# A change to a kernel

A Trainium2 kernel in Tile. Each change is traced through the code before it is run; then its result is given, and at the end why.

## The reference

~~~python
import numpy as np
def setup_inputs():
    B, S, N, D = (16, 4096, 2048, 512)
    return {'x': np.random.randn(B, S, D).astype(np.float32), 'indices': np.sort(np.stack([np.random.choice(S, N, replace=False) for _ in range(B)]), axis=1).astype(np.int64), 'w': np.random.randn(D, D).astype(np.float32)}
def reference(x, indices, w):
    B, S, D = x.shape
    N = indices.shape[1]
    b_idx = np.arange(B)[:, None]
    gathered = x[b_idx, indices, :].copy()
    cs = np.cumsum(gathered, axis=1)
    return np.matmul(cs, w).astype(np.float32)
import numpy as _np_drawn
_drawn = setup_inputs
def setup_inputs():
    _np_drawn.random.seed(137565180)
    return _drawn()
~~~

## The kernel

This version passes the check below.

~~~python
from contextlib import ExitStack
import concourse.bass as bass
import concourse.tile as tile
from concourse import bass_utils, mybir
from concourse._compat import with_exitstack
P = 128
FP32 = mybir.dt.float32
FP16 = mybir.dt.float16
U32 = mybir.dt.uint32
class Lane:
    def __init__(self, eng):
        self.eng = eng
        self.seen = {}
    def need(self, sem, value):
        if value > 0 and self.seen.get(sem.num, 0) < value:
            self.eng.wait_ge(sem, value)
            self.seen[sem.num] = value
@with_exitstack
def kernel_body(
    ctx: ExitStack,
    tc: tile.TileContext,
    x: bass.AP,
    indices: bass.AP,
    w: bass.AP,
    out: bass.AP,
):
    nc = tc.nc
    B, S, D = x.shape
    N = indices.shape[1]
    R = 2
    Q = P // R
    DC = D // P
    NT = N // P
    T = B * NT
    G = T // R
    GB = NT // R
    KI = T // P
    FIRST = R
    NG = 16
    NH = 4
    NA = 4
    NB = 2
    NC = 4
    NO = 8
    LOOP = 4
    AH = 2
    assert D == 512 and N % (R * P) == 0 and T % P == 0
    x_flat = x.rearrange("b s d -> (b s) d")
    const = ctx.enter_context(tc.tile_pool(name="const", bufs=1))
    ps = ctx.enter_context(tc.tile_pool(name="ps", bufs=1, space=bass.MemoryType.PSUM))
    idx_first = const.tile([P, FIRST, 2], U32)
    idx64 = const.tile([P, KI, 2 * P], U32)
    idxf = const.tile([P, KI, P], FP32)
    idxg = const.tile([P, KI, P], U32)
    w32 = const.tile([P, DC, D], FP32)
    w16 = const.tile([P, DC, D], FP16)
    ut = const.tile([P, R, Q], FP16)
    ident = const.tile([P, P], FP32)
    g32 = [const.tile([P, R, D], FP32, name=f"g32_{i}") for i in range(NG // R)]
    g16 = [const.tile([P, R, D], FP16, name=f"g16_{i}") for i in range(NH)]
    cst = [const.tile([P, DC, R, P], FP16, name=f"cst{i}") for i in range(NC)]
    ob = [const.tile([P, R, D], FP32, name=f"ob{i}") for i in range(NO)]
    pa = [ps.tile([P, DC, R, Q], FP32, name=f"pa{i}") for i in range(NA)]
    pb = [ps.tile([P, R, D], FP32, name=f"pb{i}") for i in range(NB)]
    ctx.enter_context(tc.tile_critical(no_gpsimd_drain=True))
    def sem(name):
        return tc.alloc_semaphore(name)
    s_first, s_w, s_ut, s_wc, s_if, s_pt, s_prep = (
        sem(f"s_{n}") for n in ("first", "w", "ut", "wc", "if", "pt", "prep")
    )
    s_idx = [sem(f"s_idx{k}") for k in range(KI)]
    s_g = [sem(f"s_g{i}") for i in range(NG)]
    s_o = [sem(f"s_o{i}") for i in range(NO)]
    s_c = sem("s_c")
    s_a = sem("s_a")
    s_d = sem("s_d")
    s_b = sem("s_b")
    s_e = sem("s_e")
    pool, pe, dve, act, sp = (
        Lane(e) for e in (nc.gpsimd, nc.tensor, nc.vector, nc.scalar, nc.sync)
    )
    def gather(t):
        g, r = divmod(t, R)
        pool.need(s_c, g + 1 - NG // R)
        if t < FIRST:
            pool.need(s_first, 16)
            ap = idx_first[:, t, 0:1]
        else:
            pool.need(s_prep, t // P + 1)
            ap = idxg[:, t // P, t % P : t % P + 1]
        nc.gpsimd.indirect_dma_start(
            out=g32[g % (NG // R)][:, r, :],
            out_offset=None,
            in_=x_flat,
            in_offset=bass.IndirectOffsetOnAxis(ap=ap, axis=0),
            element_offset=(t // NT) * S * D,
        ).then_inc(s_g[t % NG], 16)
    def cast(g):
        for t in range(R * g, R * g + R):
            act.need(s_g[t % NG], 16 * (t // NG + 1))
        act.need(s_a, R * (g - NH + 1))
        nc.scalar.copy(out=g16[g % NH][:], in_=g32[g % (NG // R)][:]).then_inc(s_c, 1)
    def sums(t, first=0):
        g, r = divmod(t, R)
        if isinstance(first, int):
            pe.need(s_c, g + 1)
            pe.need(s_ut, 4)
            pe.need(s_d, t - NA + 1)
        elif r == 0:
            nc.tensor.wait_ge(s_c, first + (g + 1))
        for c in range(DC):
            mm = nc.tensor.matmul(
                out=pa[t % NA][:, c],
                lhsT=g16[g % NH][:, r, c * P : (c + 1) * P],
                rhs=ut[:],
                start=(c == 0),
                stop=(c == DC - 1),
            )
        mm.then_inc(s_a, 1)
    def carry(t):
        g, r = divmod(t, R)
        dve.need(s_b, R * (g - NC + 1))
        dve.need(s_a, t + 1)
        dst = cst[g % NC][:, :, :, r * Q : (r + 1) * Q]
        if t % NT == 0:
            nc.vector.tensor_copy(out=dst, in_=pa[t % NA][:]).then_inc(s_d, 1)
            return
        e = (r - 1) % R
        last = cst[(t - 1) // R % NC][:, :, R - 1, e * Q + Q - 1 : e * Q + Q]
        dve.need(s_d, t)
        nc.vector.tensor_tensor(
            out=dst,
            in0=pa[t % NA][:],
            in1=last.unsqueeze(2).broadcast_to([P, DC, R, Q]),
            op=mybir.AluOpType.add,
        ).then_inc(s_d, 1)
    def project(g, j, first=0):
        if isinstance(first, int):
            pe.need(s_wc, 1)
            pe.need(s_d, R * (g + 1))
            pe.need(s_e, g - NB + 1)
        elif j == 0:
            nc.tensor.wait_ge(s_d, R * first + R * (g + 1))
            nc.tensor.wait_ge(s_e, first + (g - NB + 1))
        for c in range(DC):
            mm = nc.tensor.matmul(
                out=pb[g % NB][:, j],
                lhsT=cst[g % NC][:, c, j, :],
                rhs=w16[:, c, :],
                start=(c == 0),
                stop=(c == DC - 1),
            )
        mm.then_inc(s_b, 1)
    def drain(g):
        act.need(s_o[g % NO], 16 * (g // NO))
        act.need(s_b, R * (g + 1))
        nc.scalar.copy(out=ob[g % NO][:], in_=pb[g % NB][:]).then_inc(s_e, 1)
    def store(g):
        b, h = divmod(g, GB)
        dst = out[b, h * R * P : (h + 1) * R * P, :].rearrange("(p j) d -> p j d", j=R)
        sp.need(s_e, g + 1)
        nc.sync.dma_start(out=dst, in_=ob[g % NO][:]).then_inc(s_o[g % NO], 16)
    with nc.allow_non_contiguous_dma(reason="a few indices, one per partition"):
        nc.sync.dma_start(
            out=idx_first[:],
            in_=indices[0, 0 : FIRST * P].bitcast(U32).rearrange("(t p w) -> p t w", p=P, w=2),
        ).then_inc(s_first, 16)
    idx_rows = indices.bitcast(U32).rearrange("b (t q) -> (b t) q", q=2 * P)
    for k in range(KI):
        nc.sync.dma_start(
            out=idx64[:, k, :], in_=idx_rows[k * P : (k + 1) * P, :]
        ).then_inc(s_idx[k], 16)
    nc.sync.dma_start(out=w32[:], in_=w.rearrange("(c p) d -> p c d", p=P)).then_inc(s_w, 16)
    for g in range(G):
        store(g)
    for g in range(G - NO, G):
        sp.need(s_o[g % NO], 16 * (g // NO + 1))
    nc.gpsimd.memset(ident[:], 1.0).then_inc(s_ut, 1)
    nc.gpsimd.memset(ut[:], 1.0).then_inc(s_ut, 1)
    pool.need(s_ut, 2)
    nc.gpsimd.affine_select(
        out=ident[:],
        in_=ident[:],
        compare_op=mybir.AluOpType.is_equal,
        fill=0.0,
        base=0,
        pattern=[[-1, P]],
        channel_multiplier=1,
    ).then_inc(s_ut, 1)
    nc.gpsimd.affine_select(
        out=ut[:],
        in_=ut[:],
        compare_op=mybir.AluOpType.is_ge,
        fill=0.0,
        base=0,
        pattern=[[1, R], [R, Q]],
        channel_multiplier=-1,
    ).then_inc(s_ut, 1)
    for t in range(T):
        gather(t)
    nc.gpsimd.drain()
    for k in range(KI):
        dve.need(s_idx[k], 16)
        nc.vector.tensor_copy(out=idxf[:, k, :], in_=idx64[:, k, 0::2]).then_inc(s_if, 1)
    for k in range(KI):
        pe.need(s_ut, 3)
        pe.need(s_if, k + 1)
        nc.tensor.transpose(
            out=pb[k % NB][:, 0, :P], in_=idxf[:, k, :], identity=ident[:]
        ).then_inc(s_pt, 1)
    for k in range(KI):
        dve.need(s_pt, k + 1)
        nc.vector.tensor_copy(out=idxg[:, k, :], in_=pb[k % NB][:, 0, :P]).then_inc(s_prep, 1)
    for t in range(T):
        carry(t)
    def step(g, first=0):
        for j in range(R):
            project(g, j, first)
            if not isinstance(first, int) or g + AH < G:
                sums(R * (g + AH) + j, first)
    for t in range(R * AH):
        sums(t)
    pe.need(s_prep, KI)
    for g in range(LOOP):
        step(g)
    with nc.tensor.Fori(LOOP, G - LOOP, LOOP) as first:
        for g in range(LOOP):
            step(g, first)
    for g in range(G - LOOP, G):
        step(g)
    cast(0)
    act.need(s_w, 16)
    nc.scalar.copy(out=w16[:], in_=w32[:]).then_inc(s_wc, 1)
    for g in range(1, AH + 1):
        cast(g)
    for g in range(G):
        if g + AH + 1 < G:
            cast(g + AH + 1)
        drain(g)
_INS = ['x', 'indices', 'w']
_OUTS = [((16, 2048, 512), 'float32')]
def kernel(**inputs):
    import numpy as _np
    import concourse.bacc as _bacc
    import concourse.tile as _tile
    from concourse import mybir as _mybir
    from concourse.bass_utils import run_bass_kernel_spmd as _run
    nc = _bacc.Bacc("TRN2", target_bir_lowering=False, num_devices=1)
    arrays, args = {}, []
    for name in _INS:
        a = _np.ascontiguousarray(inputs[name])
        if a.dtype.kind in "iu":
            a = a.astype(_np.int64)
        arrays[f"in_{name}_dram"] = a
        args.append(nc.dram_tensor(f"in_{name}_dram", a.shape, _mybir.dt.from_np(a.dtype), kind="ExternalInput").ap())
    for i, (shape, dtype) in enumerate(_OUTS):
        dt = _mybir.dt.from_np(_np.dtype(dtype))
        args.append(nc.dram_tensor(f"out_{i}_dram", shape, dt, kind="ExternalOutput").ap())
    with _tile.TileContext(nc) as tc:
        kernel_body(tc, *args)
    r = _run(nc, [arrays], core_ids=[0])
    got = tuple(r.results[0][f"out_{i}_dram"] for i in range(len(_OUTS)))
    return got[0]
~~~

## The check

Each version is built for the chip and then run in the instruction-level simulator with its race detector on. The run must end, and the outputs must be finite and agree with the reference within bounds. A version can fail by a data race, a semaphore race, a deadlock, NaN or inf, wrong values, a read of memory that it has not written, or a refusal by the build. The simulator fills memory that was never written with NaN and refuses most reads of bytes that still belong to an earlier tile. Tile gives a tile its slot at its first write; tiles of one tag take their slots in the order in which the code first writes them, while other ready work may be reordered; a deadlock over slots is found when the kernel is built. The race detector takes semaphore waits and drains, with what follows from them, as order. Queue order serves between TensorE's matmuls and transposes, except in the row-tile case below; on another engine it does not order a compute instruction's write after an earlier compute instruction's read, whatever the distance. It also counts as data races, when nothing orders them, two engines on one PSUM bank and 32-partition quadrant, reads included; two matmuls from different row tiles of one tiling mode into one bank and quadrant; and two Pool instructions in which different Q7 cores both read or both write the same 16 partitions, the cores being counted from each operand's start partition. A wait on an engine's compute instruction covers its earlier compute instructions. Most reads of SBUF or PSUM bytes last written under another tensor's name are refused, padding included.

## Change 1, to the kernel above

~~~diff
--- before.py
+++ after.py
@@ -35,7 +35,7 @@
     G = T // R
     GB = NT // R
     KI = T // P
-    FIRST = R
+    FIRST = 2 * R
     NG = 16
     NH = 4
     NA = 4
@@ -56,6 +56,8 @@
     w16 = const.tile([P, DC, D], FP16)
     ut = const.tile([P, R, Q], FP16)
     ident = const.tile([P, P], FP32)
+    zeros = const.tile([P, D], FP16)
+    spare = const.tile([P, 1], FP16)
     g32 = [const.tile([P, R, D], FP32, name=f"g32_{i}") for i in range(NG // R)]
     g16 = [const.tile([P, R, D], FP16, name=f"g16_{i}") for i in range(NH)]
     cst = [const.tile([P, DC, R, P], FP16, name=f"cst{i}") for i in range(NC)]
@@ -65,10 +67,14 @@
     ctx.enter_context(tc.tile_critical(no_gpsimd_drain=True))
     def sem(name):
         return tc.alloc_semaphore(name)
-    s_first, s_w, s_ut, s_wc, s_if, s_pt, s_prep = (
-        sem(f"s_{n}") for n in ("first", "w", "ut", "wc", "if", "pt", "prep")
+    s_z, s_ut, s_wc, s_if, s_pt, s_prep, s_c0, s_c1 = (
+        sem(f"s_{n}") for n in ("z", "ut", "wc", "if", "pt", "prep", "c0", "c1")
     )
+    s_first = [sem(f"s_first{k}") for k in range(2)]
+    s_w = [sem(f"s_w{c}") for c in range(DC)]
     s_idx = [sem(f"s_idx{k}") for k in range(KI)]
+    s_el = [sem(f"s_el{j}") for j in range(R)]
+    s_ol = [sem(f"s_ol{j}") for j in range(R)]
     s_g = [sem(f"s_g{i}") for i in range(NG)]
     s_o = [sem(f"s_o{i}") for i in range(NO)]
     s_c = sem("s_c")
@@ -81,9 +87,11 @@
     )
     def gather(t):
         g, r = divmod(t, R)
-        pool.need(s_c, g + 1 - NG // R)
+        if g >= NG // R:
+            pool.need(s_c0, R)
+            pool.need(s_c, g - NG // R)
         if t < FIRST:
-            pool.need(s_first, 16)
+            pool.need(s_first[g], 16)
             ap = idx_first[:, t, 0:1]
         else:
             pool.need(s_prep, t // P + 1)
@@ -100,14 +108,22 @@
             act.need(s_g[t % NG], 16 * (t // NG + 1))
         act.need(s_a, R * (g - NH + 1))
         nc.scalar.copy(out=g16[g % NH][:], in_=g32[g % (NG // R)][:]).then_inc(s_c, 1)
+    def cast_tile(t, done):
+        g, r = divmod(t, R)
+        act.need(s_g[t % NG], 16 * (t // NG + 1))
+        act.need(s_a, R * (g - NH + 1))
+        nc.scalar.copy(out=g16[g % NH][:, r], in_=g32[g % (NG // R)][:, r]).then_inc(done, 1)
     def sums(t, first=0):
         g, r = divmod(t, R)
         if isinstance(first, int):
-            pe.need(s_c, g + 1)
+            if g in (0, G - 1):
+                pe.need(s_c1 if g else s_c0, r + 1)
+            else:
+                pe.need(s_c, g)
             pe.need(s_ut, 4)
             pe.need(s_d, t - NA + 1)
         elif r == 0:
-            nc.tensor.wait_ge(s_c, first + (g + 1))
+            nc.tensor.wait_ge(s_c, first + g)
         for c in range(DC):
             mm = nc.tensor.matmul(
                 out=pa[t % NA][:, c],
@@ -136,7 +152,7 @@
         ).then_inc(s_d, 1)
     def project(g, j, first=0):
         if isinstance(first, int):
-            pe.need(s_wc, 1)
+            pe.need(s_wc, DC)
             pe.need(s_d, R * (g + 1))
             pe.need(s_e, g - NB + 1)
         elif j == 0:
@@ -160,21 +176,40 @@
         dst = out[b, h * R * P : (h + 1) * R * P, :].rearrange("(p j) d -> p j d", j=R)
         sp.need(s_e, g + 1)
         nc.sync.dma_start(out=dst, in_=ob[g % NO][:]).then_inc(s_o[g % NO], 16)
+    def drain_last(j, lane, copy):
+        g = G - 1
+        lane.need(s_o[g % NO], 16 * (g // NO))
+        lane.need(s_b, R * g + j + 1)
+        copy(out=ob[g % NO][:, j], in_=pb[g % NB][:, j]).then_inc(s_el[j], 1)
+    def store_last():
+        b, h = divmod(G - 1, GB)
+        dst = out[b, h * R * P : (h + 1) * R * P, :].rearrange("(p j) d -> p j d", j=R)
+        for j in range(R):
+            sp.need(s_el[j], 1)
+            nc.sync.dma_start(out=dst[:, j], in_=ob[(G - 1) % NO][:, j]).then_inc(s_ol[j], 16)
     with nc.allow_non_contiguous_dma(reason="a few indices, one per partition"):
-        nc.sync.dma_start(
-            out=idx_first[:],
-            in_=indices[0, 0 : FIRST * P].bitcast(U32).rearrange("(t p w) -> p t w", p=P, w=2),
-        ).then_inc(s_first, 16)
+        for k, eng in enumerate((nc.sync, nc.scalar)):
+            t = k * R
+            eng.dma_start(
+                out=idx_first[:, t : t + R, :],
+                in_=indices[0, t * P : (t + R) * P]
+                .bitcast(U32)
+                .rearrange("(t p w) -> p t w", p=P, w=2),
+            ).then_inc(s_first[k], 16)
     idx_rows = indices.bitcast(U32).rearrange("b (t q) -> (b t) q", q=2 * P)
     for k in range(KI):
         nc.sync.dma_start(
             out=idx64[:, k, :], in_=idx_rows[k * P : (k + 1) * P, :]
         ).then_inc(s_idx[k], 16)
-    nc.sync.dma_start(out=w32[:], in_=w.rearrange("(c p) d -> p c d", p=P)).then_inc(s_w, 16)
-    for g in range(G):
+    for c in range(DC):
+        nc.sync.dma_start(out=w32[:, c, :], in_=w[c * P : (c + 1) * P, :]).then_inc(s_w[c], 16)
+    for g in range(G - 1):
         store(g)
-    for g in range(G - NO, G):
+    store_last()
+    for g in range(G - NO, G - 1):
         sp.need(s_o[g % NO], 16 * (g // NO + 1))
+    for j in range(R):
+        sp.need(s_ol[j], 16)
     nc.gpsimd.memset(ident[:], 1.0).then_inc(s_ut, 1)
     nc.gpsimd.memset(ut[:], 1.0).then_inc(s_ut, 1)
     pool.need(s_ut, 2)
@@ -199,44 +234,78 @@
     for t in range(T):
         gather(t)
     nc.gpsimd.drain()
+    def busy(n):
+        pe.need(s_z, 1)
+        for _ in range(n):
+            nc.tensor.matmul(
+                out=pb[NB - 1][:, R - 1], lhsT=zeros[:, :P], rhs=zeros[:], start=True, stop=True
+            )
+    nc.vector.memset(zeros[:], 0.0).then_inc(s_z, 1)
     for k in range(KI):
         dve.need(s_idx[k], 16)
         nc.vector.tensor_copy(out=idxf[:, k, :], in_=idx64[:, k, 0::2]).then_inc(s_if, 1)
+    busy(9)
     for k in range(KI):
         pe.need(s_ut, 3)
         pe.need(s_if, k + 1)
         nc.tensor.transpose(
             out=pb[k % NB][:, 0, :P], in_=idxf[:, k, :], identity=ident[:]
         ).then_inc(s_pt, 1)
+    busy(10)
     for k in range(KI):
         dve.need(s_pt, k + 1)
         nc.vector.tensor_copy(out=idxg[:, k, :], in_=pb[k % NB][:, 0, :P]).then_inc(s_prep, 1)
+    for c in range(DC // 2, DC):
+        dve.need(s_w[c], 16)
+        nc.vector.tensor_copy(out=w16[:, c, :], in_=w32[:, c, :]).then_inc(s_wc, 1)
     for t in range(T):
         carry(t)
+    drain_last(0, dve, nc.vector.tensor_copy)
     def step(g, first=0):
         for j in range(R):
             project(g, j, first)
             if not isinstance(first, int) or g + AH < G:
                 sums(R * (g + AH) + j, first)
-    for t in range(R * AH):
+    for t in range(R):
         sums(t)
     pe.need(s_prep, KI)
-    for g in range(LOOP):
+    for j in range(R):
+        project(0, j)
+        sums(R + j)
+    for t in range(2 * R, R * (AH + 1)):
+        sums(t)
+    for g in range(1, LOOP):
         step(g)
     with nc.tensor.Fori(LOOP, G - LOOP, LOOP) as first:
         for g in range(LOOP):
             step(g, first)
-    for g in range(G - LOOP, G):
+    for g in range(G - LOOP, G - AH - 1):
         step(g)
-    cast(0)
-    act.need(s_w, 16)
-    nc.scalar.copy(out=w16[:], in_=w32[:]).then_inc(s_wc, 1)
+    project(G - 3, 0)
+    project(G - 3, 1)
+    sums(T - 2)
+    project(G - 2, 0)
+    sums(T - 1)
+    project(G - 2, 1)
+    project(G - 1, 0)
+    project(G - 1, 1)
+    act.need(s_z, 1)
+    nc.scalar.copy(out=spare[:], in_=zeros[:, :1])
+    for c in range(DC // 2):
+        act.need(s_w[c], 16)
+        nc.scalar.copy(out=w16[:, c, :], in_=w32[:, c, :]).then_inc(s_wc, 1)
+    for t in range(R):
+        cast_tile(t, s_c0)
     for g in range(1, AH + 1):
         cast(g)
-    for g in range(G):
-        if g + AH + 1 < G:
+    for g in range(G - 1):
+        if g + AH + 1 < G - 1:
             cast(g + AH + 1)
+        elif g + AH + 1 == G - 1:
+            for t in range(T - R, T):
+                cast_tile(t, s_c1)
         drain(g)
+    drain_last(1, act, nc.scalar.copy)
 _INS = ['x', 'indices', 'w']
 _OUTS = [((16, 2048, 512), 'float32')]
 def kernel(**inputs):
~~~

### Trace

1. The hunks, in order.
 - `FIRST` becomes 4, so `idx_first` is [P,4,2].
 - New SBUF tiles: `zeros` [P,512] fp16 (1024 B) and `spare` [P,1].
 - Semaphores: `s_first`, `s_w` become lists; `s_z`, `s_c0`, `s_c1`, `s_el`, `s_ol` are new.
 - `gather` waits on `s_c0`, then `s_c >= g-8`. `cast_tile` is new.
 - `sums` waits shift by one on `s_c`, with groups 0 and 127 on `s_c0`/`s_c1`.
 - `project` waits `s_wc >= 4`.
 - `drain_last`/`store_last` split group 127 over DVE, ACT and two stores.
 - Loads of `idx_first` go over SP and ACT; `w32` comes in four chunks.
 - `busy(9)` and `busy(10)` write `pb[1][:,1]`. DVE converts w16 chunks 2 and 3, ACT chunks 0 and 1.
 - PE head and tail are reordered; the ACT head is reordered and its tail split.

2. Constants: T=256, G=128, NT=16, KI=2, eight g32 slots, four g16, four pa (one bank each), two pb (two banks each). PSUM holds 4+4 = 8 banks, unchanged. SBUF is near 100 KB, so the added kilobyte is harmless.

3. Index load. Chunk k writes `idx_first[:, 2k:2k+2, :]` from indices 256k to 256k+255. Gathers 0,1 wait `s_first[0] >= 16`; gathers 2,3 have g=1 and wait `s_first[1] >= 16`. The bytes are 0-15 and 16-31 per partition, disjoint. Gather 4 waits `s_prep >= 1` and reads `idxg[:,0,4:5]`. Every index has its writer awaited.

4. Does the shifted `s_c` still count correctly? `cast(g)` now runs for g=1..126, so `s_c` equals g after cast g. Gather g=8 reuses slot 0: `pool.need(s_c0, R)` covers both tile casts. Gather g=9 wants cast 1: `s_c >= 1`. Gather g=127 wants cast 119: `s_c >= 119`. Each such cast waited for the same `s_g` semaphore's previous increment, so two gathers never share one in flight.

5. `sums`. t=0 waits `s_c0 >= 1` and reads only `g16[0][:,0]`; t=1 waits 2. t=2 waits `s_c >= 1`, cast 1. Inside the loop, first=4..120, local groups 2..5, the wait is `first + g`: group 6 wants 6, group 125 wants 125. Then t=252 wants 126, the final value of `s_c`. t=254,255 want `s_c1` 1 and 2. No count exceeds its supply.

6. `cast_tile`. For t=254 it waits `s_g[14] >= 256` and `s_a >= 248`, which is sums through t=247, group 123, the last user of g16 slot 3. Tile 255 has the same guard with `s_g[15]`. The write after the PE read is ordered.

7. PE head: busy 9, transposes, busy 10, sums 0,1, `s_prep >= 2`, project(0,0), sums 2, project(0,1), sums 3,4,5, step(1). Tiles stay ascending, so `s_a` and `s_b` still number them. sums 4 waits `s_d >= 1`, sums 5 `s_d >= 2`; project(0,0) waits `s_d >= 2`. Step(1) does sums 6,7, step(3) sums 10,11, and the loop begins at group 6. Nothing is skipped or doubled.

8. Could the head deadlock? DVE runs memset, idxf copies, idxg copies, two w16 chunks, then carries. Those need only SP loads, Pool's `s_ut` and the transposes. ACT runs its two w16 chunks, tile casts 0,1, casts 1,2,3, then `drain(0)` at `s_b >= 2`. project(0,1) stands behind sums 2, which needs cast 1, issued earlier. sums 8 wants cast 4, on ACT before `drain(1)`, and project(2,0) wants only `drain(0)`. No cycle closes.

9. `busy` on PSUM. It waits `s_z >= 1`, writes 512 fp32 columns, exactly the second bank of pb1. The idxg copies read `pb[k][:,0,:P]`, the first banks. The next user is project(1,1), also PE, with `start`; the Trainium skill states that matmuls start and complete in program order. Its zeros are cleared from significance by that start. `drain(1)` reads after `s_b >= 4`. No second engine meets this bank early.

10. w16. `s_wc` receives two increments from ACT and two from DVE; the sole wait is for 4, the total, so interleaving does not matter. `w[c*P:(c+1)*P,:]` matches the old "(c p)" layout. `spare` is written once from `zeros[:, :1]` after `s_z` and never read.

11. PE tail: step(124) does project 124 and sums 252,253; then project(125,0), project(125,1), sums 254, project(126,0), sums 255, project(126,1), project(127,0/1). sums 254 and 255 wait `s_d` 251 and 252. ACT at g=124 runs both tile casts before `drain(124)`, needing `s_b >= 250`. `drain(125)` needs 252, supplied before sums 254. Project(127,0) needs `s_d >= 256` and `s_e >= 126`, from `drain(125)`. Progress holds to the end.

12. Is the split last drain a bank conflict? DVE waits `s_b >= 255` and reads the first bank of pb1 while PE may write the second; ACT waits 256 and reads the second. They are separate banks. The Trainium skill ties collisions to the same bank and quadrant. The earlier ACT read by `drain(125)` precedes through `s_e`, PE and `s_b`. PSUM reads are legal for both engines.

13. `ob[7]`: both lanes wait `s_o[7] >= 240`, fifteen stores (7..119), so store 119 has finished reading. DVE writes half 0, ACT half 1. `store_last` waits each `s_el[j] >= 1` and writes interleaved rows 2p+j, each 512 contiguous values. SP finally waits `s_o` 0..6 at 256 and both `s_ol` at 16. Store 119 was already awaited by the lanes behind `s_el`.

14. DVE adds no write over something it read earlier without order: zeros, w16 halves and ob[7] are fresh or guarded. The fp16 conversion is as before, so values stay within the former error.

15. Weighing: no fault found. The riskiest new access is DVE reading `pb[1][:,0]` beside PE and ACT, closed by `lane.need(s_b, R * g + j + 1)` and the bank split. The expectation is a clean run.

Verdict before the run: it passes the check (chance of passing: 93 in 100).

### Result

The version passed the check. It also gave the right result on a Trainium2 chip.

## Why change 1 passed

A near version failed with a semaphore race:

~~~text
SemaphoreRace: Activation (I-3344) increments semaphore 108:s_e1 from 1 to 2 and is not ordered after SP (I-366)'s wait for it >= 1, which can be met by DVE (I-2192) (incremented it to 1) and also by this update: on hardware the wait may pass after either.
~~~

From that version to this one:

~~~diff
--- before.py
+++ after.py
@@ -68,10 +68,11 @@
     def sem(name):
         return tc.alloc_semaphore(name)
-    s_z, s_ut, s_wc, s_if, s_pt, s_prep, s_c0, s_c1, s_e1 = (
-        sem(f"s_{n}") for n in ("z", "ut", "wc", "if", "pt", "prep", "c0", "c1", "e1")
+    s_z, s_ut, s_wc, s_if, s_pt, s_prep, s_c0, s_c1 = (
+        sem(f"s_{n}") for n in ("z", "ut", "wc", "if", "pt", "prep", "c0", "c1")
     )
     s_first = [sem(f"s_first{k}") for k in range(2)]
     s_w = [sem(f"s_w{c}") for c in range(DC)]
     s_idx = [sem(f"s_idx{k}") for k in range(KI)]
+    s_el = [sem(f"s_el{j}") for j in range(R)]
     s_ol = [sem(f"s_ol{j}") for j in range(R)]
     s_g = [sem(f"s_g{i}") for i in range(NG)]
@@ -180,10 +181,10 @@
         lane.need(s_o[g % NO], 16 * (g // NO))
         lane.need(s_b, R * g + j + 1)
-        copy(out=ob[g % NO][:, j], in_=pb[g % NB][:, j]).then_inc(s_e1, 1)
+        copy(out=ob[g % NO][:, j], in_=pb[g % NB][:, j]).then_inc(s_el[j], 1)
     def store_last():
         b, h = divmod(G - 1, GB)
         dst = out[b, h * R * P : (h + 1) * R * P, :].rearrange("(p j) d -> p j d", j=R)
         for j in range(R):
-            sp.need(s_e1, j + 1)
+            sp.need(s_el[j], 1)
             nc.sync.dma_start(out=dst[:, j], in_=ob[(G - 1) % NO][:, j]).then_inc(s_ol[j], 16)
     with nc.allow_non_contiguous_dma(reason="a few indices, one per partition"):
~~~

The easiest place to break is the split drain of group 127. `drain_last(0, dve, nc.vector.tensor_copy)` and `drain_last(1, act, nc.scalar.copy)` increment from two engines. They wait for `s_b` 255 and 256, and nothing makes one copy finish before the other.

The near version gave both increments to one `s_e1`, and SP waited with `sp.need(s_e1, j + 1)`. Its message says the wait for >= 1 could be met by DVE (I-2192) and also by Activation (I-3344). ACT's increment first would therefore release the store of half 0 before DVE had written it. The rule comes from the message: a wait must not be one that different, unordered increments can meet.

Here `.then_inc(s_el[j], 1)` and `sp.need(s_el[j], 1)` give each semaphore one increment, by one engine, with one wait value. Each store then follows its own copy.

`s_wc` also mixes ACT and DVE, but its only wait is `pe.need(s_wc, DC)`, the total of 2 + 2 = 4, which needs every increment. `s_c0` and `s_c1` are raised to 2 by ACT alone, in its queue order. The data side holds too: the two copies read different banks of `pb[1]`, and both lanes wait `s_o[7]` at 16 * 15 = 240 before writing `ob[7]`.

The trace in hindsight. The forecast was right. Steps 12 and 13 carried most of it: separate banks, `s_b` 255 and 256, `s_o[7]` at 240, and one wait per store. Step 10 tested mixed increments for `s_wc` and closed them by the total of 4. Step 13 cited `s_el[j] >= 1` but never asked why one semaphore per half is needed, which is the fault of the near version; that risk was passed over rather than closed. One sentence of step 8 is too narrow: it lists the carries among the DVE work that needs only SP loads, Pool's `s_ut` and the transposes, but `carry` also waits for `s_a`, and from group 4 on for `s_b`; the step's conclusion stands, because ACT issues the casts that sums need before the drains that could block them, and the carries that sums need are of earlier tiles. The pass settles for the checker the `busy` writes beside the `idxg` copies, the reordered PE tail and the two-engine `s_wc`. The separate chip run gave the right result.

To carry over. When a change splits one engine's last copy over two engines, check, for every wait below the total on a semaphore that both of them increment, that each increment the wait does not count is ordered after the wait or after the increments it counts; a shared semaphore is also sound where its only wait is for the sum of all increments.
